# A change to a kernel

A Trainium2 kernel in raw Bass for eight cores. Each change is traced through the code before it is run; then its result is given, and at the end why.

## The inputs

From the reference program:

~~~python
D_MODEL = 1024
BATCH = 1
SEQ = 1024
DEPTH = 2
N_MIXERS = 3
ROPE_THETA = 500000.0
EPS = 1e-6
BLOCK = 128
A_HEADS = 16
A_KV_HEADS = 4
A_HEAD_DIM = D_MODEL // A_HEADS
A_ROT_DIM = A_HEAD_DIM // 4
A_WINDOW = 128
B_CONV_WIDTH = 3
C_HEADS = 16
C_NOPE_DIM = 64
C_ROPE_DIM = 32
C_V_DIM = 64
C_Q_RANK = 384
C_KV_RANK = 256
D_FF = ((8 * D_MODEL + 767) // 768) * 256
N_LAYERS_A = (DEPTH + N_MIXERS - 1) // N_MIXERS
N_LAYERS_B = (DEPTH + N_MIXERS - 2) // N_MIXERS
N_LAYERS_C = DEPTH // N_MIXERS
kernel_name = 'hybrid_swa_sink_shortconv_mla_swiglu'
_drawn_inputs = setup_inputs
def setup_inputs(seed: int = 0) -> dict:
    key = jax.random.key(seed)
    ks = jax.random.split(key, 24)
    d = D_MODEL
    out_scale = (2 * DEPTH) ** -0.5
    qkv_width = (A_HEADS + 2 * A_KV_HEADS) * A_HEAD_DIM
    dqk = C_NOPE_DIM + C_ROPE_DIM
    return {
        'x': _normal(ks[0], (BATCH, SEQ, d), 1.0),
        'positions': jax.random.randint(ks[1], (BATCH, 1), 0, 4096, dtype=jnp.int32) + jnp.arange(SEQ, dtype=jnp.int32)[None, :],
        'mix_norm': 1.0 + _normal(ks[2], (DEPTH, d), 0.02),
        'ffn_norm': 1.0 + _normal(ks[3], (DEPTH, d), 0.02),
        'a_w_qkv': _normal(ks[4], (N_LAYERS_A, d, qkv_width), d ** -0.5),
        'a_q_norm': 1.0 + _normal(ks[5], (N_LAYERS_A, A_HEAD_DIM), 0.02),
        'a_k_norm': 1.0 + _normal(ks[6], (N_LAYERS_A, A_HEAD_DIM), 0.02),
        'a_sinks': _normal(ks[7], (N_LAYERS_A, A_HEADS), 0.5),
        'a_w_o': _normal(ks[8], (N_LAYERS_A, A_HEADS * A_HEAD_DIM, d), (A_HEADS * A_HEAD_DIM) ** -0.5 * out_scale),
        'b_w_in': _normal(ks[9], (N_LAYERS_B, d, 3 * d), d ** -0.5),
        'b_conv_w': _normal(ks[10], (N_LAYERS_B, B_CONV_WIDTH, d), B_CONV_WIDTH ** -0.5),
        'b_w_out': _normal(ks[11], (N_LAYERS_B, d, d), d ** -0.5 * out_scale),
        'c_w_down': _normal(ks[12], (N_LAYERS_C, d, C_Q_RANK + C_KV_RANK + C_ROPE_DIM), d ** -0.5),
        'c_q_a_norm': 1.0 + _normal(ks[13], (N_LAYERS_C, C_Q_RANK), 0.02),
        'c_kv_a_norm': 1.0 + _normal(ks[14], (N_LAYERS_C, C_KV_RANK), 0.02),
        'c_w_q_up': _normal(ks[15], (N_LAYERS_C, C_Q_RANK, C_HEADS * dqk), C_Q_RANK ** -0.5),
        'c_w_kv_up': _normal(ks[16], (N_LAYERS_C, C_KV_RANK, C_HEADS * (C_NOPE_DIM + C_V_DIM)), C_KV_RANK ** -0.5),
        'c_q_norm': 1.0 + _normal(ks[17], (N_LAYERS_C, dqk), 0.02),
        'c_k_norm': 1.0 + _normal(ks[18], (N_LAYERS_C, dqk), 0.02),
        'c_w_o': _normal(ks[19], (N_LAYERS_C, C_HEADS * C_V_DIM, d), (C_HEADS * C_V_DIM) ** -0.5 * out_scale),
        'f_w_gate_up': _normal(ks[20], (DEPTH, d, 2 * D_FF), d ** -0.5),
        'f_w_down': _normal(ks[21], (DEPTH, D_FF, d), D_FF ** -0.5 * out_scale),
    }
def setup_inputs(seed=0):
    import zlib
    import numpy as np
    out = dict(_drawn_inputs(seed))
    spreads = {}
    factors = {'mix_norm': 3.528, 'ffn_norm': 4.784, 'a_q_norm': 8.0, 'a_k_norm': 8.0, 'a_sinks': 29.915}
    for name, (base, spread) in spreads.items():
        noise = np.random.default_rng([zlib.crc32(name.encode()), seed]).standard_normal(out[name].shape)
        drawn = base * np.exp(spread * noise) if base else spread * noise
        out[name] = jnp.asarray(drawn.astype(out[name].dtype))
    for name, factor in factors.items():
        out[name] = (out[name] * factor).astype(out[name].dtype)
    return out
~~~

## The kernel

This version passes the check below. Parts that the changes do not touch are left out, as marked.

~~~python
import concourse.bass as bass
import numpy as np
from concourse import mybir
F32 = mybir.dt.float32
F32R = mybir.dt.float32r
I32 = mybir.dt.int32
ALU = mybir.AluOpType
ACT = mybir.ActivationFunctionType
N_CORES = 8
P = 128
D = 1024
S = 1024
KT = D // P
OWN = S // N_CORES
CW = 3
HALO = CW - 1
EPS = 1e-6
FF = ((8 * D + 767) // 768) * 256
FF_TILES = FF // P
HQ, HKV, HD = 16, 4, 64
GRP = HQ // HKV
WINDOW = 128
ROT = HD // 4
THETA = 500000.0
NEG = -1e30
FULL = OWN + HALO
CTX = FULL + WINDOW
T_CTX, T_FULL, T_OWN = slice(0, CTX), slice(CTX - FULL, CTX), slice(CTX - OWN, CTX)
QB = FULL // 2
KB = QB + WINDOW - 1
KH = KB // 2
KEY0 = CTX - FULL - WINDOW + 1
KEY_TILES = [KEY0 + QB * qt + KH * kt for qt in range(2) for kt in range(2)]
PIECE = 2048
TV, TO = 2, 5
TQ = (0, 1, 3, 4)
PER_HALF = KT // 2
WARM = 4
N_UNITS = 8
GU0 = TO + 4
DN0 = GU0 + FF_TILES
CU = DN0 + FF_TILES // 2
BB = CU + KT
OUT = BB + KT // 2
GU1 = OUT + KT // 2
DN1 = GU1 + FF_TILES
N_PIECES = DN1 + FF_TILES // 2
PER_PIECE = PIECE // P
SLOTS = 13
RING = 4
AHEAD = RING
E_CU, E_BB = FF_TILES, FF_TILES + KT
MUL_FFN1, MUL_CONV = FF_TILES + KT // 2, FF_TILES
FF_PAIRS = FF_TILES // 2
G_MIX, G_FFN, G_CONV = 0, 2 * KT, 4 * KT
G_Q = G_CONV + CW * KT
G_K = G_Q + 1
G_SINK = G_K + 1
G_INV = G_SINK + 4 * N_UNITS
G_COLS = G_INV + 1
C_ID, C_PERM, C_ONE, C_HALF, C_MASK = 0, P, 2 * P, 2 * P + 1, 2 * P + 4
C_COLS = C_MASK + 2 * KB
HALF_X, HALF_W = PER_HALF * CTX, PER_HALF * 2 * P
FIRST_COLS = (HALF_W + HALF_X + G_COLS, HALF_W + HALF_X)
C_AT = (CTX + 7) // 8 * 8
SQ_STEPS = int(np.log2(KT))
ANGLE_STEPS = 12
ROUND = 1.5 * 2.0 ** 23
PI_IN = 3.1415925
PASSES = ((0, 0), (0, 1), (1, 0))
class Sums:
    def __init__(self, first, kt, stage, before, banks):
        self.first, self.kt, self.stage, self.before, self.banks = first, kt, stage, before, banks
        self.pieces = KT * kt // PER_PIECE
    def at_piece_end(self, m):
        return self.kt * (m + 1) % PER_PIECE == 0
    def ended(self, m):
        if self.at_piece_end(m):
            return True, self.first + self.kt * (m + 1) // PER_PIECE
        return False, self.before + sum(not self.at_piece_end(i) for i in range(m + 1))
    def tiles_of(self, i):
        return [m for m in range(KT) if (self.kt * (m + 1) - 1) // PER_PIECE == i]
SUMS_F0 = Sums(DN0, FF_TILES, 1, 0, (5, 6, 7))
OUT_AT = FF_TILES - KT
def parts_of(x, bits, n):
    out = []
    for _ in range(n):
        e = 2.0 ** (np.floor(np.log2(abs(x))) - bits + 1)
        out.append(np.round(x / e) * e)
        x -= out[-1]
    return out
TWO_PI = parts_of(2 * np.pi, 8, 4)
def head_of(i, t, half):
    return (2 * (i // 2) + half) * GRP + (i % 2) * 2 + t
def decoder_kernel(nc, ctx, t, out):
    base = (nc.sbuf_base + 127) // 128 * 128
    at = [0]
    def sb(name, shape, dt, over=None):
        size = int(np.prod(shape)) * 4
        offset = at[0] if over is None else over
        if over is None:
            at[0] += (size + 31) // 32 * 32
        return nc.alloc_sbuf_tensor_at(name, [P] + shape, dt, offset=int(base + offset))
    RAW = [sb(f"RAW{s}", [PIECE], F32) for s in range(SLOTS)]
    W_LO = [sb(f"W_LO{s}", [PIECE], F32R, over=4 * PIECE * s) for s in range(SLOTS)]
    W_HI = sb("W_HI", [RING, PIECE], F32R)
    first_at = []
    FIRST, XH, WK = [], [], []
# ... lines 109 to 113 left out
    GT = FIRST[0][:, HALF_W + HALF_X:HALF_W + HALF_X + G_COLS]
    xsq_at = at[0]
    XSQ = sb("XSQ", [KT, CTX], F32)
    PT = sb("PT", [3, 2, 4 * QB], F32, over=xsq_at)
    PAIR_ROW = (2 * CTX * 4 + 31) // 32 * 32
    h_at = at[0]
    H = sb("H", [KT, CTX], F32)
    HR = sb("HR", [2, KT, OWN], F32R, over=h_at)
    o_at = at[0]
    OH = sb("OH", [4, 2, FULL], F32)
    at[0] = o_at + 7424
    ROW = (CTX * 4 + 31) // 32 * 32
    ANG = sb("ANG", [2, CTX], F32, over=o_at)
    POSF, TURNS = sb("POSF", [CTX], F32, over=o_at + 3 * ROW), sb("TURNS", [CTX], F32, over=o_at + 4 * ROW)
    COS, SIN, RSB = sb("COS", [CTX], F32), sb("SIN", [CTX], F32), sb("RSB", [CTX], F32)
    TABLES = sb("TABLES", [C_AT + C_COLS], F32)
    CONST, POSI = TABLES[:, C_AT:C_AT + C_COLS], TABLES[:, 0:CTX].bitcast(I32)
    NEGS = sb("NEGS", [4 * N_UNITS], F32)
    FETCH = sb("FETCH", [1], F32)
    MH, NS = sb("MH", [12], F32), sb("NS", [2, 12], F32)
    NQ, NEGG = sb("NQ", [2], F32), sb("NEGG", [1], F32)
    KNS, QNS = sb("KNS", [2, 12], F32), sb("QNS", [4, 2, 8], F32)
    STAT = sb("STAT", [3, 5, 4], F32)
    attention = at[0]
    K2 = sb("K2", [2, CTX], F32, over=xsq_at + PAIR_ROW)
    KSQ = sb("KSQ", [2, CTX], F32, over=o_at + 5 * ROW)
    KG, K1, KR, VT = (sb(n, [2, CTX], F32) for n in "KG K1 KR VT".split())
    VTOK = sb("VTOK", [4, HKV * HD], F32, over=first_at[0])
    QSQ, Q1 = sb("QSQ", [2, 2, FULL], F32, over=first_at[1]), sb("Q1", [2, FULL], F32, over=first_at[1] + 4 * 4 * FULL)
    QG, Q2 = sb("QG", [2, 2, FULL], F32), sb("Q2", [2, FULL], F32)
    QR = sb("QR", [4, 2, FULL], F32)
    PR = sb("PR", [3, 4, KB], F32)
    at[0] = attention
    a_at = at[0]
    AR = sb("AR", [FF_TILES, 2, OWN], F32R)
    A = sb("A", [FF_TILES, FULL], F32, over=a_at)
    SUM = sb("SUM", [2, 2, FULL], F32)
    A32, SG = sb("A32", [2, 2, OWN], F32, over=first_at[0]), sb("SG", [2, 2 * OWN], F32, over=first_at[1])
    XT = sb("XT", [D], F32, over=xsq_at + PAIR_ROW)
    XSQ2 = sb("XSQ2", [D // 2], F32, over=xsq_at)
    SS = sb("SS", [2], F32)
    Y = sb("Y", [KT, OWN], F32, over=o_at)
    Z = sb("Z", [2, FULL], F32, over=first_at[1] + 2080)
    PS = nc.alloc_psum_tensor("PS", [P, 8, 512], F32)
    IDN, PERM = CONST[:, C_ID:C_ID + P], CONST[:, C_PERM:C_PERM + P]
    ONE, HALVES = CONST[:, C_ONE:C_ONE + 1], CONST[:, C_HALF:C_HALF + 2]
    def sem(name):
        return ctx.enter_context(nc.semaphore(name))
    first_in, k_used, zeros_set = [sem(f"first_in{h}") for h in range(2)], sem("k_used"), sem("zeros_set")
    stg = [sem(f"stg{s}") for s in range(SLOTS)]
    s_tables, s_out = sem("s_tables"), sem("s_out")
    w_hi, w_split, w_used = sem("w_hi"), sem("w_split"), sem("w_used")
    mh_set, ang, trig, negs = sem("mh_set"), sem("ang"), sem("trig"), sem("negs")
    n_sq, n_acc, n_ss, n_mean, n_pow, n_bc, n_rs, n_hi, n_lo = (sem("n_" + s) for s in "sq acc ss mean pow bc rs hi lo".split())
    k_g, k_sq, k_ss, k_mean, k_pow, k_bc, k_rot, k_1, k_2, k_t, k_r = (
        sem("k_" + s) for s in "g sq ss mean pow bc rot 1 2 t r".split())
    q_g, q_sq, q_ss, q_mean, q_pow, q_rot, q_1, q_2, q_r = (sem("q_" + s) for s in "g sq ss mean pow rot 1 2 r".split())
    v_ev, v_tr, v_tok = sem("v_ev"), sem("v_tr"), sem("v_tok")
    a_sc, a_ttr, a_nm, a_exp, a_den, a_inv, a_pn, a_pt, a_ptc, a_pv = (
        sem("a_" + s) for s in "sc ttr nm exp den inv pn pt ptc pv".split())
    o_out, o_sum, x_add = sem("o_out"), sem("o_sum"), sem("x_add")
    e_rs = sem("e_rs")
    silu_done, mul_done, act_hi, act_lo = sem("silu_done"), sem("mul_done"), sem("act_hi"), sem("act_lo")
    z_done, y_step, y_rs, d_done = sem("z_done"), sem("y_step"), sem("y_rs"), sem("d_done")
    xt_tr, xt_done, t_done, y_half, out_ready = sem("xt_tr"), sem("xt_done"), sem("t_done"), sem("y_half"), sem("out_ready")
    c_hi, c_lo, o_half, xt_sum, xn_tr, xt_sq = (sem(n) for n in "c_hi c_lo o_half xt_sum xn_tr xt_sq".split())
    S_BANKS, PT_BANKS, O_BANK = (0, 1), (4, 5), 6
    K_STATS, START_NORM = 2, 3
    Q_BANKS = (7, 6, 7, 3)
    OUT_BANKS = (2, 7, 3)
    OUT_TILES = (slice(0, 3), slice(3, 6), slice(6, KT))
    SETS = (0, 2, 5)
    XT_BANKS, N_BANKS = (7, 4), (4, 5)
    NORM_TOKENS = (T_CTX, T_FULL, T_FULL, T_OWN)
    NORM_GAIN = (G_MIX, G_FFN, G_MIX + KT, G_FFN + KT)
    NORM_BLOCKS = (3, 2, 2, 1)
    NORM_BANK = 4
    T_BANKS, Y_BANK = (4, 5), 6
    HALF_D = (slice(0, D // 2), slice(D // 2, D))
    KBLK = CTX // 3
    def sum_tile(k):
        return PS[:, N_BANKS[k // 2 % 2], k % 2 * P:(k % 2 + 1) * P]
    def x_of(k):
        return XH[k // PER_HALF][:, k % PER_HALF]
    def width(s):
        return s.stop - s.start
    def q_off(tile, qt):
        return tile * FULL + qt * QB
    def sync_program(sp):
        for h in range(2):
            sp.dma_start(FIRST[h][:], t[f"first{h}"]).then_inc(first_in[h], 16)
        sp.dma_start(TABLES[:], t["tables"]).then_inc(s_tables, 16)
        for p in range(N_PIECES):
            if p >= SLOTS:
                sp.wait_ge(w_used, p - SLOTS + 1)
            sp.dma_start(RAW[p % SLOTS][:], t["weights"][p]).then_inc(stg[p % SLOTS], 16)
        for h in range(2):
            sp.wait_ge(out_ready, h + 1)
            sp.dma_start(out[:, HALF_D[h]], XT[:, HALF_D[h]]).then_inc(s_out, 16)
        sp.wait_ge(s_out, 32)
    def tensor_program(pe):
        mm = nc.tensor.matmul
        def norm_stats(n):
            tok, nb = NORM_TOKENS[n], NORM_BLOCKS[n]
            w, bank = width(tok) // nb, NORM_BANK if n else START_NORM
            pe.wait_ge(n_acc, SQ_STEPS + (KT - 1) * n)
            for b in range(nb):
                c0 = tok.start + b * w
                i = mm(PS[0:w, bank, 400 + b:401 + b], XSQ[:, 0, c0:c0 + w], ONE, start=True, stop=True)
            if n == 0:
                for qt in range(2):
                    c0 = T_FULL.start + qt * QB
                    i = mm(PS[0:QB, bank, 404 + qt:405 + qt], XSQ[:, 0, c0:c0 + QB], ONE, start=True, stop=True)
            i.then_inc(n_ss, 1)
        def norm_spread(n):
            tok, nb = NORM_TOKENS[n], NORM_BLOCKS[n]
            w, bank = width(tok) // nb, NORM_BANK if n else START_NORM
            pe.wait_ge(n_pow, n + 1)
            for b in range(nb):
                i = mm(PS[:, bank, b * w:(b + 1) * w], NS[0:w, 1, b:b + 1].broadcast_to([w, P]), IDN[0:w, 0:w],
                       start=True, stop=True)
            i.then_inc(n_bc, 1)
        def product(p, bank, col, tok, fresh=None, at=0):
            n = width(tok)
            for k in range(KT):
                if fresh is not None:
                    pe.wait_ge(n_hi, KT * fresh + k + 1)
                c = k * 256 + col
                i = mm(PS[:, bank, at:at + n], RAW[p % SLOTS][:, c:c + P], H[:, k, tok], start=(k == 0), stop=(k == KT - 1))
            return i
        def down_part(sums, m, first, end, operand, n, ready):
            for k in range(first, end):
# ... lines 246 to 253 left out
                if q % PER_PIECE == PER_PIECE - 1:
                    i.then_inc(w_used, 1)
                elif k == sums.kt - 1:
                    i.then_inc(d_done, 1)
        def down(sums, operand, n, ready, first=0):
            for m in range(first, KT):
                if m >= 3:
                    pe.wait_ge(x_add, KT * sums.stage + m - 2)
                down_part(sums, m, 0, sums.kt, operand, n, ready)
        def loaded(p):
            pe.wait_ge(stg[p % SLOTS], 16 * (p // SLOTS + 1))
        def split(p):
            pe.wait_ge(w_split, p - OUT + 1)
        def keys():
            for k in range(KT):
                pe.wait_ge(n_hi, k + 1)
                if k % PER_HALF == 0:
                    pe.wait_ge(first_in[k // PER_HALF], 16)
                for tile in range(2):
                    i = mm(PS[:, tile, 0:CTX], WK[k // PER_HALF][:, k % PER_HALF, tile * P:(tile + 1) * P], H[:, k, T_CTX],
                           start=(k == 0), stop=(k == KT - 1))
            i.then_inc(k_used, 1)
        def keys_rotated():
            pe.wait_ge(s_tables, 16)
            pe.wait_ge(k_g, 1)
            for tile in range(2):
                i = mm(PS[:, PT_BANKS[tile], 0:CTX], PERM, KG[:, tile, :], start=True, stop=True)
            i.then_inc(k_rot, 1)
        def keys_stats():
            pe.wait_ge(k_sq, 1)
            for b in range(3):
                for tile in range(2):
                    c = 4 * b + 2 * tile
                    i = mm(PS[0:KBLK, K_STATS, c:c + 2], KSQ[:, tile, b * KBLK:(b + 1) * KBLK], HALVES, start=True, stop=True)
            i.then_inc(k_ss, 1)
        def keys_spread():
            pe.wait_ge(k_2, 1)
            pe.wait_ge(k_pow, 1)
            for tile in range(2):
                for b in range(3):
                    for half in range(2):
                        c = 4 * b + 2 * tile + half
                        f = KNS[0:KBLK, 1, c:c + 1].broadcast_to([KBLK, HD])
                        i = mm(PS[HD * half:HD * half + HD, PT_BANKS[tile], b * KBLK:(b + 1) * KBLK], f, IDN[0:KBLK, 0:KBLK],
                               start=True, stop=True)
            i.then_inc(k_bc, 1)
        def queries(i, tile):
            if tile == 0:
                loaded(TQ[i])
                if i == 2:
                    pe.wait_ge(q_2, 1)
                    pe.wait_ge(q_mean, 1)
                if i == 3:
                    pe.wait_ge(v_tok, 1)
            m = product(TQ[i], Q_BANKS[i], tile * P, T_FULL, at=tile * FULL)
            if tile:
                m.then_inc(w_used, 1)
        def queries_rotated(i):
            pe.wait_ge(q_g, i + 1)
            pe.wait_ge(q_sq, i + 1)
            mm(PS[:, Q_BANKS[i], 0:2 * FULL], PERM, QG[:, i % 2, :, :].rearrange("p t n -> p (t n)"),
               start=True, stop=True).then_inc(q_rot, 1)
            for qt in range(2):
                for tile in range(2):
                    c = 400 + 4 * qt + 2 * tile
                    m = mm(PS[0:QB, Q_BANKS[i], c:c + 2], QSQ[:, i % 2, tile, qt * QB:(qt + 1) * QB], HALVES, start=True, stop=True)
            m.then_inc(q_ss, 1)
        def context_values(tile):
            if tile == 0:
                loaded(TV)
                pe.wait_ge(k_mean, 1)
            else:
                pe.wait_ge(n_rs, 1)
            for k in range(KT):
                c = k * 256 + tile * P
                i = mm(PS[:, 2 + tile, 0:CTX], RAW[TV][:, c:c + P], H[:, k, T_CTX], start=(k == 0), stop=(k == KT - 1))
            if tile:
                i.then_inc(w_used, 1)
        def values_transposed():
            pe.wait_ge(v_ev, 1)
            for j, c0 in enumerate(KEY_TILES):
                for tile in range(2):
                    c = (j % 2) * 256 + tile * P
                    i = nc.tensor.transpose(PS[0:KH, 2 + j // 2, c:c + P], VT[:, tile, c0:c0 + KH], IDN)
            i.then_inc(v_tr, 1)
# ... lines 339 to 351 left out
        def probs_transposed(u):
            pe.wait_ge(a_pn, u + 1)
            if u:
                pe.wait_ge(a_ptc, u)
            for half in range(2):
                for qt in range(2):
                    for kt in range(2):
                        c = (2 * qt + kt) * QB
                        m = nc.tensor.transpose(PS[0:KH, PT_BANKS[half], c:c + QB],
                                                PR[0:QB, u % 3, 2 * half + qt, kt * KH:(kt + 1) * KH], IDN[0:QB, 0:QB])
            m.then_inc(a_pt, 1)
        def values(u):
            i, tile = u // 2, u % 2
            pe.wait_ge(a_ptc, u + 1)
            if u == 0:
                pe.wait_ge(v_tok, 1)
                pe.wait_ge(q_2, 2)
                pe.wait_ge(q_mean, 2)
            elif tile == 0:
                pe.wait_ge(o_out, i)
            for qt in range(2):
                for kt in range(2):
                    for half in range(2):
                        j, g = 2 * qt + kt, 2 * (i // 2) + half
                        m = mm(PS[HD * half:HD * half + HD, O_BANK, q_off(tile, qt):q_off(tile, qt) + QB],
                               VTOK[0:KH, j, HD * g:HD * g + HD], PT[0:KH, u % 3, half, j * QB:(j + 1) * QB],
                               start=(kt == 0), stop=(kt == 1))
            m.then_inc(a_pv, 1)
        def attended(i, first, end):
            if first == 0:
                loaded(TO + i)
                pe.wait_ge(o_out, i + 1)
            for m in range(first, end):
                b = m // 3
                if i == 0 and b and m % 3 == 0:
                    pe.wait_ge(q_2, 2 + b)
                    pe.wait_ge(q_mean, 2 + b)
                for t in range(2):
                    c, at = t * D + m * P, m % 3 * FULL
                    j = mm(PS[:, OUT_BANKS[b], at:at + FULL], RAW[(TO + i) % SLOTS][:, c:c + P], OH[:, i, t, :],
                           start=(i == 0 and t == 0 and m % 3 == 0), stop=(i == 3 and t == 1 and m in (2, 5, KT - 1)))
                if m == KT - 1:
                    j.then_inc(w_used, 1)
                elif i == 3 and m in (2, 5):
                    j.then_inc(o_sum, 1)
        pe.wait_ge(zeros_set, 1)
        zeros = PR[:, 0, :, :].rearrange("p a b -> p (a b)")
        for i in range(WARM):
            mm(PS[:, 7, :], zeros[:, 0:P], zeros[:, 0:4 * P], start=True, stop=True)
        keys()
        queries(0, 0)
        keys_rotated()
        keys_stats()
        norm_stats(0)
        queries(0, 1)
        queries(1, 0)
        queries_rotated(0)
        keys_spread()
        queries(1, 1)
        norm_spread(0)
        scores(0)
        context_values(0)
        queries_rotated(1)
        scores(1)
        context_values(1)
        probs_transposed(0)
        scores(2)
# ... lines 419 to 457 left out
        def gated(p, e, cols, tok, norm=None, between=None):
            loaded(p)
            if e >= E_BB + 3:
                pe.wait_ge(mul_done, MUL_CONV + e - E_BB - 2)
            elif e >= 3:
                pe.wait_ge(e_rs, e - 2)
            product(p, SETS[e % 3], cols[0], tok, norm)
            if between:
                between()
            product(p, SETS[e % 3] + 1, cols[1], tok).then_inc(w_used, 1)
        def own_transposed():
            pe.wait_ge(n_rs, 3)
            for m in range(KT):
                i = nc.tensor.transpose(PS[:, XT_BANKS[m // 4], m % 4 * P:(m % 4 + 1) * P], x_of(m)[:, T_OWN], IDN)
            i.then_inc(xt_tr, 1)
        def gated_tiles(first, e, count, tok, norm=None):
            for j in range(count):
                beside = (lambda: norm_stats(norm), lambda: norm_spread(norm))[j - 1] if norm and 1 <= j < 3 else None
                if norm == 2 and j == KT // 2:
                    beside = own_transposed
                gated(first + j, e + j, (0, P), tok, norm if j == 0 else None, beside)
        gated_tiles(GU0, 0, FF_TILES, T_FULL, 1)
        pe.wait_ge(e_rs, FF_TILES - 1)
        down(SUMS_F0, lambda k: A[:, k, :], FULL, lambda k: (mul_done, k + 1))
        gated_tiles(CU, E_CU, KT, T_FULL, 2)
        gated_tiles(BB, E_BB, KT // 2, T_OWN)
        def weight(p, w):
            return W_LO[p % SLOTS][:] if w else W_HI[:, (p - OUT) % RING, :]
        def sum_transposed(h):
            pe.wait_ge(xt_sum, h + 1)
            pe.wait_ge(*((xt_done, 2), (n_lo, 4))[h])
            for k in range(4 * h, 4 * h + 4):
                i = nc.tensor.transpose(sum_tile(k), XT[:, k * P:(k + 1) * P], IDN)
            i.then_inc(xn_tr, 1)
        pe.wait_ge(mul_done, MUL_CONV + 3)
        for c in range(4):
            h, p = c // 2, OUT + c
            split(p)
            for k in range(4 * (c % 2), 4 * (c % 2) + 4):
                if h == 0:
                    pe.wait_ge(c_lo, k // 2 + 1)
                for w, a in PASSES:
                    at = k % 4 * (D // 2)
                    i = mm(PS[:, Y_BANK + h, :], AR[:, OUT_AT + k, a, :], weight(p, w)[:, at:at + D // 2],
                           start=(k == 0 and (w, a) == PASSES[0]), stop=(k == KT - 1 and (w, a) == PASSES[-1]))
            i.then_inc(w_used, 1)
            if c == 2:
                sum_transposed(0)
        def inner_transposed(q):
            pe.wait_ge(mul_done, MUL_FFN1 + q + 1)
            if q == 0:
                pe.wait_ge(n_mean, 4)
            if q >= 2:
                pe.wait_ge(act_lo, q - 1)
            for f in range(2):
                i = nc.tensor.transpose(PS[:, T_BANKS[q % 2], f * P:(f + 1) * P], A32[:, q % 2, f, :], IDN)
            i.then_inc(t_done, 1)
        def pair_half(p, q, h):
            split(p)
            if q >= 4 and h == 0:
                pe.wait_ge(mul_done, MUL_FFN1 + q - 3)
            for k in range(KT // 2 * h, KT // 2 * (h + 1)):
                if q == 0:
                    pe.wait_ge(n_lo, k + 1)
                for w, a in PASSES:
                    c = 4 * P * (k % (KT // 2))
                    i = mm(PS[:, q % 4, :], HR[:, a, k, :], weight(p, w)[:, c:c + 4 * P],
                           start=(k == 0 and (w, a) == PASSES[0]), stop=(k == KT - 1 and (w, a) == PASSES[-1]))
            i.then_inc(w_used, 1)
        pair_half(GU1, 0, 0)
        sum_transposed(1)
        pair_half(GU1 + 1, 1, 0)
        pair_half(GU1 + 2, 0, 1)
        pair_half(GU1 + 3, 1, 1)
        inner_transposed(0)
        for q in range(2, FF_PAIRS):
            for h in range(2):
                pair_half(GU1 + 2 * q + h, q, h)
                if h == 0:
                    inner_transposed(q - 1)
        for n in range(FF_TILES // 2):
            p = DN1 + n
            split(p)
            last = n == FF_TILES // 2 - 1
            for f, h in [(0, 0), (1, 0), (0, 1), (1, 1)]:
                k = 2 * n + f
                pe.wait_ge(act_lo, n + 1)
                for w, a in PASSES:
                    c = f * D + h * (D // 2)
                    i = mm(PS[:, Y_BANK + h, :], AR[:, k, a, :], weight(p, w)[:, c:c + D // 2],
                           start=(k == 0 and (w, a) == PASSES[0]), stop=(k == FF_TILES - 1 and (w, a) == PASSES[-1]))
                if last and (f, h) == (1, 0):
                    i.then_inc(y_half, 1)
            i.then_inc(w_used, 1)
            if n == 0:
                inner_transposed(FF_PAIRS - 1)
    def scalar_program(act):
        def op(dst, src, f=ACT.Copy, **kw):
            return nc.scalar.activation(dst, src, f, **kw)
        def split_hi(p):
            if p >= N_PIECES:
                return
            act.wait_ge(stg[p % SLOTS], 16 * (p // SLOTS + 1))
            if p >= OUT + RING:
                act.wait_ge(w_used, p - RING + 1)
            op(W_HI[:, (p - OUT) % RING, :], RAW[p % SLOTS][:]).then_inc(w_hi, 1)
        def operand_hi(n, k):
            tok, g = NORM_TOKENS[n], NORM_GAIN[n] + k
            x = sum_tile(k) if n == 3 else x_of(k)[:, tok]
            op(HR[:, 0, k, :] if n == 3 else H[:, k, tok], x, scale=GT[:, g:g + 1]).then_inc(n_hi, 1)
        def factors(n):
            act.wait_ge(n_bc, n + 1)
            op(RSB[:, NORM_TOKENS[n]], PS[:, NORM_BANK if n else START_NORM, 0:width(NORM_TOKENS[n])]).then_inc(n_rs, 1)
        def down(sums):
            for i in range(sums.pieces):
                for m in sums.tiles_of(i):
                    act.wait_ge(x_add, KT * sums.stage + m + 1)
                    operand_hi(sums.stage + 1, m)
        act.wait_ge(mh_set, 1)
        op(FETCH[:], MH[:, 0:1])
        for h in range(2):
            act.wait_ge(first_in[h], 16)
            for k in range(PER_HALF * h, PER_HALF * (h + 1)):
                operand_hi(0, k)
        def queries_taken(i):
            act.wait_ge(w_used, TQ[i] + 1)
            if i == 0:
                act.wait_ge(negs, 2)
            if i >= 2:
                act.wait_ge(q_rot, i - 1)
                act.wait_ge(q_1, i - 1)
                act.wait_ge(q_ss, i - 1)
            q = PS[:, Q_BANKS[i], 0:2 * FULL].rearrange("p (t n) -> p t n", t=2)
            op(QG[:, i % 2, :, :], q, scale=NEGG[:]).then_inc(q_g, 1)
            op(QSQ[:, i % 2, :, :], q, ACT.Square).then_inc(q_sq, 1)
        act.wait_ge(k_used, 1)
        op(KG[:], PS[:, 0:2, 0:CTX], scale=GT[:, G_K:G_K + 1]).then_inc(k_g, 1)
        op(KSQ[:], PS[:, 0:2, 0:CTX], ACT.Square).then_inc(k_sq, 1)
# ... lines 596 to 602 left out
        def values_taken():
            act.wait_ge(v_tr, 1)
            op(VTOK[0:KH, :, :].rearrange("p (a b) n -> p a (b n)", a=2), PS[0:KH, 2:4, :]).then_inc(v_tok, 1)
        def exponentials(u):
            act.wait_ge(a_nm, u + 1)
            for j in range(4):
                op(PR[0:QB, u % 3, j, :], PR[0:QB, u % 3, j, :], ACT.Exp, scale=-1.0, bias=STAT[0:QB, u % 3, 0, j:j + 1],
                   accum_out=STAT[0:QB, u % 3, 2, j:j + 1])
            op(STAT[0:QB, u % 3, 3, :], STAT[0:QB, u % 3, 1, :], ACT.Exp).then_inc(a_exp, 1)
        def probs_taken(u):
            act.wait_ge(a_pt, u + 1)
            if u >= 3:
                act.wait_ge(a_pv, u - 2)
            op(PT[0:KH, u % 3, :, :], PS[0:KH, PT_BANKS[0]:PT_BANKS[1] + 1, 0:4 * QB]).then_inc(a_ptc, 1)
        def out_taken(i):
            act.wait_ge(a_pv, 2 * i + 2)
            op(OH[:, i, :, :], PS[:, O_BANK, 0:2 * FULL].rearrange("p (t n) -> p t n", t=2)).then_inc(o_out, 1)
# ... lines 620 to 654 left out
        def first_tap(j):
            act.wait_ge(z_done, j + 1)
            if j:
                act.wait_ge(y_step, CW * j)
            op(Y[:, j, :], Z[:, j % 2, 0:OWN], scale=GT[:, G_CONV + j:G_CONV + j + 1]).then_inc(y_step, 1)
        for j in range(KT):
# ... lines 661 to 664 left out
            if j == KT // 2 + 1:
                act.wait_ge(xt_tr, 1)
                for h in range(2):
                    op(XT[:, HALF_D[h]], PS[:, XT_BANKS[h], :]).then_inc(xt_done, 1)
            if j >= KT - 2:
                split_hi(OUT + j - (KT - 2))
        first_tap(KT - 1)
        def conv_hi(c):
            act.wait_ge(mul_done, MUL_CONV + c + 1)
            op(AR[:, OUT_AT + 2 * c:OUT_AT + 2 * c + 2, 0, :], A[:, 2 * c:2 * c + 2, 0:OWN]).then_inc(c_hi, 1)
        def sum_squared(h):
            act.wait_ge(xt_sum, h + 1)
            op(XSQ2[:], XT[:, HALF_D[h]], ACT.Square, scale=D ** -0.5, accum_out=SS[:, h:h + 1]).then_inc(xt_sq, 1)
        def normed_hi(h):
            act.wait_ge(xn_tr, h + 1)
            for k in range(4 * h, 4 * h + 4):
                operand_hi(3, k)
        split_hi(OUT + 2)
        conv_hi(0)
        split_hi(OUT + 3)
        conv_hi(1)
        conv_hi(2)
        conv_hi(3)
        split_hi(GU1)
        split_hi(GU1 + 1)
        sum_squared(0)
        normed_hi(0)
        split_hi(GU1 + 2)
        split_hi(GU1 + 3)
        normed_hi(1)
        sum_squared(1)
        def transposed_hi(q):
            act.wait_ge(t_done, q + 1)
            op(AR[:, 2 * q:2 * q + 2, 0, :], PS[:, T_BANKS[q % 2], 0:2 * P].rearrange("p (f n) -> p f n", f=2)).then_inc(act_hi, 1)
        act.wait_ge(n_pow, 4)
        for q in range(FF_PAIRS):
            p = GU1 + 2 * q
            if q:
                split_hi(p + AHEAD)
                transposed_hi(q - 1)
            act.wait_ge(w_used, p + (2 if q else 3))
            if q >= 2:
                act.wait_ge(mul_done, MUL_FFN1 + q - 1)
            op(SG[:, q % 2, :], PS[:, q % 4, 0:2 * P], ACT.Silu, scale=NS[:, 1, 0:1]).then_inc(silu_done, 1)
            if q == 0:
                split_hi(p + AHEAD)
            split_hi(p + 1 + AHEAD)
        for n in range(FF_TILES // 2):
            split_hi(DN1 + n + AHEAD)
            if n == 0:
                transposed_hi(FF_PAIRS - 1)
    def vector_program(dve):
        tt, ts, stt = nc.vector.tensor_tensor, nc.vector.tensor_scalar, nc.vector.scalar_tensor_tensor
        def split_lo(p):
            if p >= N_PIECES:
                return
            dve.wait_ge(w_hi, p - OUT + 1)
            tt(W_LO[p % SLOTS][:], RAW[p % SLOTS][:], W_HI[:, (p - OUT) % RING, :].bitcast(F32), ALU.subtract).then_inc(w_split, 1)
        def norm_mean(n):
            nb = NORM_BLOCKS[n]
            w = width(NORM_TOKENS[n]) // nb
            dve.wait_ge(n_ss, n + 1)
            bank = NORM_BANK if n else START_NORM
            i = ts(NS[0:w, 0, 0:nb], PS[0:w, bank, 400:400 + nb], 1.0 / D, EPS, ALU.mult, ALU.add)
            if n == 0:
                i = ts(NQ[0:QB, :], PS[0:QB, bank, 404:406], 1.0 / D, EPS, ALU.mult, ALU.add)
            i.then_inc(n_mean, 1)
        def operand_lo(k):
            g = NORM_GAIN[3] + k
            dve.wait_ge(n_hi, KT * 3 + k // 2 * 2 + 2)
            stt(HR[:, 1, k, :], sum_tile(k), GT[:, g:g + 1], HR[:, 0, k, :].bitcast(F32), ALU.mult, ALU.subtract).then_inc(n_lo, 1)
        dve.wait_ge(first_in[0], 16)
        ts(NEGS[:], GT[:, G_SINK:G_SINK + 4 * N_UNITS], -1.0, None, ALU.mult).then_inc(negs, 1)
        ts(NEGG[:], GT[:, G_Q:G_Q + 1], -1.0, None, ALU.mult).then_inc(negs, 1)
        r, quarter = ANG[:, 0, :], ANG[:, 1, :]
        reduction = [lambda: nc.vector.tensor_copy(POSF[:], POSI[:]),
                     lambda: ts(r, POSF[:], GT[:, G_INV:G_INV + 1], None, ALU.mult),
                     lambda: ts(TURNS[:], r, 1 / (2 * np.pi), None, ALU.mult),
                     lambda: ts(TURNS[:], TURNS[:], ROUND, None, ALU.add),
                     lambda: ts(TURNS[:], TURNS[:], -ROUND, None, ALU.add)]
        for part in TWO_PI:
            reduction.append(lambda part=part: stt(r, TURNS[:], -float(part), r, ALU.mult, ALU.add))
# ... lines 747 to 750 left out
        def reduce_angles():
            for i in range(ANGLE_STEPS):
                if i:
                    dve.wait_ge(ang, i)
                reduction[i]().then_inc(ang, 1)
# ... lines 756 to 758 left out
        while half > 1:
# ... lines 760 to 762 left out
            else:
                dve.wait_ge(n_acc, int(np.log2(KT // half)) - 1)
            tt(XSQ[:, 0:half, :], XSQ[:, 0:half, :], XSQ[:, half:2 * half, :], ALU.add).then_inc(n_acc, 1)
        def keys_sine():
            dve.wait_ge(trig, 2)
            dve.wait_ge(k_rot, 1)
            tt(K2[:], PS[:, PT_BANKS[0]:PT_BANKS[1] + 1, 0:CTX], SIN[:].unsqueeze(1).broadcast_to([P, 2, CTX]),
               ALU.mult).then_inc(k_2, 1)
        def keys_mean():
            dve.wait_ge(n_mean, 1)
            dve.wait_ge(k_ss, 1)
            by_block = "p (b c) -> p b c"
            stt(KNS[0:KBLK, 0, :].rearrange(by_block, b=3), NS[0:KBLK, 0, 0:3].unsqueeze(2).broadcast_to([KBLK, 3, 4]), HD * EPS,
                PS[0:KBLK, K_STATS, 0:12].rearrange(by_block, b=3), ALU.mult, ALU.add).then_inc(k_mean, 1)
        def keys_added():
            dve.wait_ge(k_1, 1)
            dve.wait_ge(k_2, 1)
            tt(K1[:], K1[:], K2[:], ALU.add).then_inc(k_t, 1)
        def keys_normed():
            dve.wait_ge(k_t, 1)
            dve.wait_ge(k_bc, 1)
            stt(KR[:], K1[:], float(HD ** 0.5), PS[:, PT_BANKS[0]:PT_BANKS[1] + 1, 0:CTX], ALU.mult, ALU.mult).then_inc(k_r, 1)
        def queries_sine(i):
            dve.wait_ge(q_ss, i + 1)
            if i:
                dve.wait_ge(q_r, i)
            tt(Q2[:], PS[:, Q_BANKS[i], 0:2 * FULL].rearrange("p (t n) -> p t n", t=2),
               SIN[:, T_FULL].unsqueeze(1).broadcast_to([P, 2, FULL]), ALU.mult).then_inc(q_2, 1)
        def queries_mean(i):
            by_block = "p (b c) -> p b c"
            stt(QNS[0:QB, i, 0, :].rearrange(by_block, b=2), NQ[0:QB, :].unsqueeze(2).broadcast_to([QB, 2, 4]), HD * EPS,
                PS[0:QB, Q_BANKS[i], 400:408].rearrange(by_block, b=2), ALU.mult, ALU.add).then_inc(q_mean, 1)
        def queries_added(i):
            dve.wait_ge(q_1, i + 1)
            dve.wait_ge(q_2, i + 1)
            tt(QR[:, i, :, :], Q1[:], Q2[:], ALU.add).then_inc(q_r, 1)
        def queries_finished(i):
            queries_sine(i)
            queries_mean(i)
            queries_added(i)
        def context_scaled():
            dve.wait_ge(w_used, TV + 1)
            dve.wait_ge(n_rs, 1)
            tt(VT[:], PS[:, 2:4, 0:CTX], RSB[:].unsqueeze(1).broadcast_to([P, 2, CTX]), ALU.mult).then_inc(v_ev, 1)
        keys_sine()
        norm_mean(0)
# ... lines 809 to 812 left out
        def masked(u):
# ... lines 814 to 826 left out
            dve.wait_ge(a_ttr, 4 * (u + 1))
            tt(STAT[0:QB, u % 3, 1, :], STAT[0:QB, u % 3, 0, :], NEGS[0:QB, 4 * u:4 * u + 4], ALU.subtract).then_inc(a_nm, 1)
        def denominators(u):
            dve.wait_ge(a_exp, u + 1)
            tt(STAT[0:QB, u % 3, 2, :], STAT[0:QB, u % 3, 2, :], STAT[0:QB, u % 3, 3, :], ALU.add).then_inc(a_den, 1)
            dve.wait_ge(a_den, u + 1)
            nc.vector.reciprocal(STAT[0:QB, u % 3, 4, :], STAT[0:QB, u % 3, 2, :]).then_inc(a_inv, 1)
# ... lines 834 to 850 left out
        def down(sums, tok):
            n = width(tok)
            for i in range(sums.pieces):
                for m in sums.tiles_of(i):
                    piece_ended, count = sums.ended(m)
                    dve.wait_ge(w_used if piece_ended else d_done, count)
                    tt(x_of(m)[:, tok], x_of(m)[:, tok], PS[:, sums.banks[m % 3], 0:n], ALU.add).then_inc(x_add, 1)
        def scaled(p, e, norm=None):
            if norm:
                dve.wait_ge(n_rs, norm + 1)
            dve.wait_ge(w_used, p + 1)
            tt(SUM[:, e % 2, :, :], PS[:, SETS[e % 3]:SETS[e % 3] + 2, 0:FULL],
               RSB[:, T_FULL].unsqueeze(1).broadcast_to([P, 2, FULL]), ALU.mult).then_inc(e_rs, 1)
        for b, tiles in enumerate(OUT_TILES):
            dve.wait_ge(*((o_sum, 1), (o_sum, 2), (w_used, TO + 4))[b])
            for h in range(2):
                ms = [m for m in range(tiles.start, tiles.stop) if m // PER_HALF == h]
                if ms:
                    x = XH[h][:, ms[0] % PER_HALF:ms[-1] % PER_HALF + 1, T_FULL]
                    at, n = ms[0] % 3 * FULL, len(ms)
                    tt(x, x, PS[:, OUT_BANKS[b], at:at + n * FULL].rearrange("p (m n) -> p m n", n=FULL), ALU.add).then_inc(x_add, n)
        norm_mean(1)
        for j in range(FF_TILES):
            if j >= 2:
                dve.wait_ge(mul_done, j - 1)
            scaled(GU0 + j, j, 1 if j == 0 else None)
            dve.wait_ge(silu_done, j + 1)
            tt(A[:, j, :], SG[:, j % 2, 0:FULL], SUM[:, j % 2, 1, :], ALU.mult).then_inc(mul_done, 1)
        down(SUMS_F0, T_FULL)
        norm_mean(2)
        def taps(j):
            for i in range(1, CW):
                dve.wait_ge(y_step, CW * j + i)
                tap = GT[:, G_CONV + i * KT + j:G_CONV + i * KT + j + 1]
                stt(Y[:, j, :], Z[:, j % 2, i:i + OWN], tap, Y[:, j, :], ALU.mult, ALU.add).then_inc(y_step, 1)
        for j in range(KT):
            if j >= 2:
                dve.wait_ge(z_done, j - 1)
            scaled(CU + j, E_CU + j, 2 if j == 0 else None)
            if j:
                taps(j - 1)
            if j >= KT - 2:
                split_lo(OUT + j - (KT - 2))
        def conv_lo(c):
            dve.wait_ge(c_hi, c + 1)
            tt(AR[:, OUT_AT + 2 * c:OUT_AT + 2 * c + 2, 1, :], A[:, 2 * c:2 * c + 2, 0:OWN],
               AR[:, OUT_AT + 2 * c:OUT_AT + 2 * c + 2, 0, :].bitcast(F32), ALU.subtract).then_inc(c_lo, 1)
        for c in range(KT // 2):
            if c == 0:
                taps(KT - 1)
            dve.wait_ge(w_used, BB + c + 1)
            dve.wait_ge(y_rs, 2 * c + 2)
            b = SETS[(E_BB + c) % 3]
            tt(A[:, 2 * c:2 * c + 2, 0:OWN], PS[:, b:b + 2, 0:OWN], Y[:, 2 * c:2 * c + 2, :], ALU.mult).then_inc(mul_done, 1)
            if c < 2:
                split_lo(OUT + 2 + c)
            conv_lo(c)
        def summed(h):
            dve.wait_ge(w_used, OUT + 2 * h + 2)
            tt(XT[:, HALF_D[h]], XT[:, HALF_D[h]], PS[:, Y_BANK + h, :], ALU.add).then_inc(xt_sum, 1)
        dve.wait_ge(xt_done, 2)
        split_lo(GU1)
        summed(0)
        for k in range(4):
            operand_lo(k)
        split_lo(GU1 + 1)
        summed(1)
        split_lo(GU1 + 2)
        for k in range(4, KT):
            operand_lo(k)
        split_lo(GU1 + 3)
        dve.wait_ge(xt_sq, 2)
        ts(NS[:, 0, 0:1], SS[:, 0:1], SS[:, 1:2], EPS, ALU.add, ALU.add).then_inc(n_mean, 1)
        def transposed_lo(q):
            dve.wait_ge(act_hi, q + 1)
            tt(AR[:, 2 * q:2 * q + 2, 1, :], PS[:, T_BANKS[q % 2], 0:2 * P].rearrange("p (f n) -> p f n", f=2),
               AR[:, 2 * q:2 * q + 2, 0, :].bitcast(F32), ALU.subtract).then_inc(act_lo, 1)
        for q in range(FF_PAIRS):
            p = GU1 + 2 * q
            if q:
                split_lo(p + AHEAD)
                transposed_lo(q - 1)
            dve.wait_ge(silu_done, FF_TILES + q + 1)
            if q >= 2:
                dve.wait_ge(t_done, q - 1)
            stt(A32[:, q % 2, :, :].rearrange("p f n -> p (f n)"), PS[:, q % 4, 2 * P:4 * P], NS[:, 1, 0:1], SG[:, q % 2, :],
                ALU.mult, ALU.mult).then_inc(mul_done, 1)
            if q == 0:
                split_lo(p + AHEAD)
            split_lo(p + 1 + AHEAD)
        for n in range(FF_TILES // 2):
            split_lo(DN1 + n + AHEAD)
            if n == 0:
                transposed_lo(FF_PAIRS - 1)
        for h in range(2):
            dve.wait_ge(*((y_half, 1), (w_used, N_PIECES))[h])
            tt(XT[:, HALF_D[h]], XT[:, HALF_D[h]], PS[:, Y_BANK + h, :], ALU.add).then_inc(out_ready, 1)
    def pool_program(pool):
        tt, ts = nc.gpsimd.tensor_tensor, nc.gpsimd.tensor_scalar
        nc.gpsimd.memset(PR[:, 0, 0:3, :], 0.0).then_inc(zeros_set, 1)
        nc.gpsimd.memset(MH[:], -0.5).then_inc(mh_set, 1)
        pool.wait_ge(mh_set, 1)
        def squares(n, k):
            tok = NORM_TOKENS[n]
            tt(XSQ[:, k, tok], x_of(k)[:, tok], x_of(k)[:, tok], ALU.mult).then_inc(n_sq, 1)
        def norm_pow(n):
            nb = NORM_BLOCKS[n]
            w = width(NORM_TOKENS[n]) // nb
            pool.wait_ge(n_mean, n + 1)
            tt(NS[0:w, 1, 0:nb], NS[0:w, 0, 0:nb], MH[0:w, 0:nb], ALU.pow).then_inc(n_pow, 1)
        for h in range(2):
            pool.wait_ge(first_in[h], 16)
            for k in range(PER_HALF * h, PER_HALF * (h + 1)):
                squares(0, k)
        def queries_cosine(i):
            pool.wait_ge(q_g, i + 1)
            if i:
                pool.wait_ge(q_r, i)
            tt(Q1[:], QG[:, i % 2, :, :], COS[:, T_FULL].unsqueeze(1).broadcast_to([P, 2, FULL]), ALU.mult).then_inc(q_1, 1)
        def queries_power(i):
            pool.wait_ge(q_mean, i + 1)
            tt(QNS[0:QB, i, 1, :], QNS[0:QB, i, 0, :], MH[0:QB, 0:8], ALU.pow).then_inc(q_pow, 1)
        def normed(u):
            pool.wait_ge(a_inv, u + 1)
            tt(PR[0:QB, u % 3, :, :], PR[0:QB, u % 3, :, :], STAT[0:QB, u % 3, 4, :].unsqueeze(2).broadcast_to([QB, 4, KB]),
               ALU.mult).then_inc(a_pn, 1)
        pool.wait_ge(k_g, 1)
        pool.wait_ge(trig, 2)
        tt(K1[:], KG[:], COS[:].unsqueeze(1).broadcast_to([P, 2, CTX]), ALU.mult).then_inc(k_1, 1)
        pool.wait_ge(k_mean, 1)
        tt(KNS[0:KBLK, 1, :], KNS[0:KBLK, 0, :], MH[0:KBLK, :], ALU.pow).then_inc(k_pow, 1)
        queries_cosine(0)
        norm_pow(0)
# ... lines 984 to 996 left out
        def down_squares(stage):
            n, tok = stage + 1, NORM_TOKENS[stage + 1]
            for m in range(KT):
                pool.wait_ge(x_add, KT * stage + m + 1)
                squares(n, m)
                if m:
                    pool.wait_ge(n_sq, KT * n + m + 1)
                    if m > 1:
                        pool.wait_ge(n_acc, SQ_STEPS + (KT - 1) * (n - 1) + m - 1)
                    tt(XSQ[:, 0, tok], XSQ[:, 0, tok], XSQ[:, m, tok], ALU.add).then_inc(n_acc, 1)
            norm_pow(stage + 1)
        down_squares(0)
        down_squares(1)
        def conv_scaled(j):
            pool.wait_ge(y_step, CW * (j + 1))
            tt(Y[:, j, :], Y[:, j, :], RSB[:, T_OWN], ALU.mult).then_inc(y_rs, 1)
        for j in range(KT):
            e = E_CU + j
            pool.wait_ge(e_rs, e + 1)
            if j >= 2:
                pool.wait_ge(y_step, CW * (j - 1))
            tt(Z[:, j % 2, :], SUM[:, e % 2, 0, :], SUM[:, e % 2, 1, :], ALU.mult).then_inc(z_done, 1)
            if j:
                conv_scaled(j - 1)
# ... lines 1021 to 1028 left out
def by_rows(w):
    return w.reshape(-1, P, w.shape[1]).transpose(1, 0, 2).reshape(P, -1)
def in_turn(w):
    tiles = w.reshape(-1, P, KT, P).transpose(1, 2, 0, 3).reshape(P, -1)
    return list(tiles.reshape(P, -1, PIECE).transpose(1, 0, 2))
def weight_pieces(a_w_qkv, a_w_o, b_w_in, b_w_out, f_w_gate_up, f_w_down):
    pieces = [None] * N_PIECES
    def cols(w, at, n):
        return w[:, at:at + n]
    wqkv, wo, win, wout = a_w_qkv[0], a_w_o[0], b_w_in[0], b_w_out[0]
# ... lines 1039 to 1051 left out
        at = (GU1 + q, GU1 + q + 2) if q < 2 else (GU1 + 2 * q, GU1 + 2 * q + 1)
# ... lines 1053 to 1063 left out
def frequencies():
    c = np.zeros((P, 1), np.float32)
    inv = np.float32(THETA) ** (-np.arange(0, ROT, 2, dtype=np.float32) / np.float32(ROT))
    for head in range(0, P, HD):
        c[head:head + ROT, 0] = np.tile(inv, 2)
    return c
# ... lines 1070 to 1084 left out
def kernel(x, positions, mix_norm, ffn_norm, a_w_qkv, a_q_norm, a_k_norm, a_sinks, a_w_o, b_w_in, b_conv_w, b_w_out,
# ... lines 1086 to 1092 left out
    twice = lambda a: np.tile(asnp(a)[0], 2)[:, None]
    sinks = [asnp(a_sinks)[0, head_of(u // 2, u % 2, half)] for u in range(N_UNITS) for half in range(2) for _ in range(2)]
    params = np.concatenate([by_part(mix_norm), by_part(ffn_norm), by_part(b_conv_w), twice(a_q_norm), twice(a_k_norm),
                             np.tile(np.stack(sinks)[None, :], (P, 1)), frequencies()], 1)
    before = CTX - OWN
# ... lines 1098 to 1112 left out
    tensors = {name: nc.dram_tensor("in_" + name, a.shape, mybir.dt.from_np(a.dtype), kind="ExternalInput").ap()
               for name, a in maps[0].items()}
    out = nc.dram_tensor("out_x", (OWN, D), F32, kind="ExternalOutput").ap()
# ... lines 1116 to 1121 left out
~~~

## The check

Each version is built for the chip and then run in the instruction-level simulator with its race detector on. The run must end, and the outputs must be finite and agree with the reference within bounds. A version can fail by a data race, a semaphore race, a deadlock, NaN or inf, wrong values, a read of memory that it has not written, or a refusal by the build. The simulator fills memory that was never written with NaN and refuses most reads of bytes that still belong to an earlier tile.

## Change 1, to the kernel above

~~~diff
--- before.py
+++ after.py
@@ -35,7 +35,7 @@
 TV, TO = 2, 5
 TQ = (0, 1, 3, 4)
 PER_HALF = KT // 2
-WARM = 4
+EARLY = 4
 N_UNITS = 8
 GU0 = TO + 4
 DN0 = GU0 + FF_TILES
@@ -46,9 +46,9 @@
 DN1 = GU1 + FF_TILES
 N_PIECES = DN1 + FF_TILES // 2
 PER_PIECE = PIECE // P
-SLOTS = 13
-RING = 4
-AHEAD = RING
+SLOTS = 12
+RING = 5
+AHEAD = RING - 1
 E_CU, E_BB = FF_TILES, FF_TILES + KT
 MUL_FFN1, MUL_CONV = FF_TILES + KT // 2, FF_TILES
 FF_PAIRS = FF_TILES // 2
@@ -159,7 +159,7 @@
     ONE, HALVES = CONST[:, C_ONE:C_ONE + 1], CONST[:, C_HALF:C_HALF + 2]
     def sem(name):
         return ctx.enter_context(nc.semaphore(name))
-    first_in, k_used, zeros_set = [sem(f"first_in{h}") for h in range(2)], sem("k_used"), sem("zeros_set")
+    first_in, k_used = [sem(f"first_in{h}") for h in range(2)], sem("k_used")
     stg = [sem(f"stg{s}") for s in range(SLOTS)]
     s_tables, s_out = sem("s_tables"), sem("s_out")
     w_hi, w_split, w_used = sem("w_hi"), sem("w_split"), sem("w_used")
@@ -206,6 +206,8 @@
         for p in range(N_PIECES):
             if p >= SLOTS:
                 sp.wait_ge(w_used, p - SLOTS + 1)
+            elif p >= EARLY:
+                sp.wait_ge(w_used, p - EARLY + 1)
             sp.dma_start(RAW[p % SLOTS][:], t["weights"][p]).then_inc(stg[p % SLOTS], 16)
         for h in range(2):
             sp.wait_ge(out_ready, h + 1)
@@ -394,10 +396,6 @@
                     j.then_inc(w_used, 1)
                 elif i == 3 and m in (2, 5):
                     j.then_inc(o_sum, 1)
-        pe.wait_ge(zeros_set, 1)
-        zeros = PR[:, 0, :, :].rearrange("p a b -> p (a b)")
-        for i in range(WARM):
-            mm(PS[:, 7, :], zeros[:, 0:P], zeros[:, 0:4 * P], start=True, stop=True)
         keys()
         queries(0, 0)
         keys_rotated()
@@ -683,9 +681,9 @@
         conv_hi(0)
         split_hi(OUT + 3)
         conv_hi(1)
+        split_hi(GU1)
         conv_hi(2)
         conv_hi(3)
-        split_hi(GU1)
         split_hi(GU1 + 1)
         sum_squared(0)
         normed_hi(0)
@@ -700,13 +698,14 @@
         for q in range(FF_PAIRS):
             p = GU1 + 2 * q
             if q:
-                split_hi(p + AHEAD)
+                if q > 1:
+                    split_hi(p + AHEAD)
                 transposed_hi(q - 1)
             act.wait_ge(w_used, p + (2 if q else 3))
             if q >= 2:
                 act.wait_ge(mul_done, MUL_FFN1 + q - 1)
             op(SG[:, q % 2, :], PS[:, q % 4, 0:2 * P], ACT.Silu, scale=NS[:, 1, 0:1]).then_inc(silu_done, 1)
-            if q == 0:
+            if q < 2:
                 split_hi(p + AHEAD)
             split_hi(p + 1 + AHEAD)
         for n in range(FF_TILES // 2):
@@ -905,11 +904,12 @@
             if c < 2:
                 split_lo(OUT + 2 + c)
             conv_lo(c)
+            if c == 1:
+                split_lo(GU1)
         def summed(h):
             dve.wait_ge(w_used, OUT + 2 * h + 2)
             tt(XT[:, HALF_D[h]], XT[:, HALF_D[h]], PS[:, Y_BANK + h, :], ALU.add).then_inc(xt_sum, 1)
         dve.wait_ge(xt_done, 2)
-        split_lo(GU1)
         summed(0)
         for k in range(4):
             operand_lo(k)
@@ -928,14 +928,15 @@
         for q in range(FF_PAIRS):
             p = GU1 + 2 * q
             if q:
-                split_lo(p + AHEAD)
+                if q > 1:
+                    split_lo(p + AHEAD)
                 transposed_lo(q - 1)
             dve.wait_ge(silu_done, FF_TILES + q + 1)
             if q >= 2:
                 dve.wait_ge(t_done, q - 1)
             stt(A32[:, q % 2, :, :].rearrange("p f n -> p (f n)"), PS[:, q % 4, 2 * P:4 * P], NS[:, 1, 0:1], SG[:, q % 2, :],
                 ALU.mult, ALU.mult).then_inc(mul_done, 1)
-            if q == 0:
+            if q < 2:
                 split_lo(p + AHEAD)
             split_lo(p + 1 + AHEAD)
         for n in range(FF_TILES // 2):
@@ -947,7 +948,6 @@
             tt(XT[:, HALF_D[h]], XT[:, HALF_D[h]], PS[:, Y_BANK + h, :], ALU.add).then_inc(out_ready, 1)
     def pool_program(pool):
         tt, ts = nc.gpsimd.tensor_tensor, nc.gpsimd.tensor_scalar
-        nc.gpsimd.memset(PR[:, 0, 0:3, :], 0.0).then_inc(zeros_set, 1)
         nc.gpsimd.memset(MH[:], -0.5).then_inc(mh_set, 1)
         pool.wait_ge(mh_set, 1)
         def squares(n, k):
~~~

### Trace

1. The hunks in order.
- `WARM` becomes `EARLY = 4`.
- `SLOTS` goes 13 to 12, `RING` 4 to 5, and `AHEAD` stays 4 (`RING - 1`). This touches RAW, W_LO, W_HI and `stg`.
- The semaphore `zeros_set` goes.
- sync: pieces below SLOTS and from EARLY on wait on `w_used`.
- tensor: the wait on `zeros_set` and four matmuls from PR into bank 7 go.
- scalar: `split_hi(GU1)` moves between `conv_hi(1)` and `conv_hi(2)`; at q = 1 the first split moves behind the Silu.
- vector: `split_lo(GU1)` moves to the end of trip c == 1; the q = 1 split moves the same way.
- pool: the memset of `PR[:, 0, 0:3, :]` goes.

2. Constants: FF = 2816, FF_TILES = 22, GU0 = 9, DN0 = 31, CU = 42, BB = 50, OUT = 54, GU1 = 58, DN1 = 80, N_PIECES = 91. RAW shrinks by 2048 * 4 = 8192 bytes and W_HI grows by 8192 bytes. Both are allocated first, so every later offset and the total stay put. `over=4 * PIECE * s` still lands W_LO{s} on RAW{s}.

3. Can the throttle on early loads deadlock? Piece 4 waits for `w_used` 1, piece 5 for 2, piece 8 for 5, piece 11 for 8; piece 12 then waits for 1, already met. The tensor queue consumes piece 0 in `queries(0, 1)`, 1 in `queries(1, 1)`, 2 in `context_values(1)`, then 3 and 4, then 5 to 8 in `attended`. The left-out part of that sequence is bounded by `act.wait_ge(w_used, TQ[i] + 1)` and `(w_used, TO + 4)`, which require that numbering. Loading piece k needs only piece k-4 consumed. Piece 0 is among the four unthrottled loads, and the `keys` weights come through `first_in`. No cycle.

4. RAW reuse. Piece p waits for `w_used` p-11, so piece p-12 in the same slot has been consumed. Piece 58 goes to slot 10 and waits for 47; its target is 16 * (58 // 12 + 1) = 80. Users take the slot as `p % SLOTS` and the target as `p // SLOTS + 1`. Could two DMAs count on one `stg` at once? Piece 70 waits for `w_used` 59, which follows the matmuls of 58, which follow `split(58)`, which follows `w_hi` and so the `stg` wait. The Trainium skill's DMA page warns about in-flight DMAs sharing a semaphore; here the second starts only after the first is fully counted and used. The slot expression in `down_part` is left out.

5. W_HI ring of five. The write for p carries `if p >= OUT + RING: act.wait_ge(w_used, p - RING + 1)`. Piece 58 takes fresh ring slot 4 without a wait. Piece 59 (slot 0) waits for 55, so 54 is consumed; 63 (slot 4) waits for 59, so 58 is consumed. The vector read of the old tile is covered too, since the matmul of p-5 waited for `w_split` p-5-53. `weight` indexes with the same `(p - OUT) % RING`.

6. Do the two split sequences stay in numeric order, as the counters require? Scalar: 54, 55 in the conv loop, 56, 57, 58, 59, 60, 61; q = 0 gives 62, 63; q = 1 skips the front call and gives 64, 65 behind Silu; q = 2 gives 66 in front and 67 behind; q = 10 gives 82, 83; the last loop gives 84 to 90, and later numbers return. Vector: 54, 55, then 56 at c = 0, 57 and 58 at c = 1, then 59, 60, 61, then the same loop. No number is missed or doubled.

7. Does moving piece 58 forward block the conv stage? The vector queue at c = 1 now waits for `w_hi` 5. The scalar queue reaches `split_hi(58)` after `conv_hi(1)`, which needs `mul_done` 24, incremented before that vector wait. The scalar also needs DMA 58, hence `w_used` 47, meaning piece 46 in the CU stage, already behind: at c = 1 the vector queue waited for `w_used` 52. The vector queue then reaches c = 2 and gives `mul_done` 25, which the tensor queue awaits before OUT. Open.

8. `split_hi(59)` needs piece 54 consumed. That needs `mul_done` 25, `w_split` 1 and `c_lo` 2; `conv_lo(1)` precedes the new `split_lo(58)`. Piece 55 needs `c_lo` 4, fed by `conv_hi(3)`, which lies before `split_hi(59)`. Then `summed(0)` needs `w_used` 56, independent of 59. `split_hi(60)` and `(61)` need 56 and 57, both reached before `sum_transposed(1)`. `summed(1)` needs 58 and sits after `split_lo(59)`, whose hi half was already queued. The chain runs forward.

9. FFN trips. q = 0: the Silu waits for `w_used` 61 (58, 59, 60 consumed), all split in the prologue; 62 and 63 need 58 and 59. q = 1: `transposed_hi(0)` waits for `t_done` 1, issued after piece 61, already split. The Silu waits for 62; the matmul queue can meanwhile use 62 and 63, then stops at most in `inner_transposed(1)` for `mul_done` 28, given by vector trip q = 1 before `split_lo(64)`. q = 2: `split_hi(66)` needs 62, the Silu needs 64, and pieces 62 and 63 are split. q = 6, p = 70: 74 needs 70, the Silu needs 72, and pieces 70 and 71 were split two trips back. q = 10: 82 needs 78, the Silu 80, 83 needs 79. Tail n = 0: 84 needs 80, then `transposed_hi(10)` waits for `t_done` 11, behind piece 80, which is split. n = 6: piece 90 needs 86, consumed with `act_lo` up to 7. No cycle.

10. The looser ring waits drop edges that older code had. Does an access lean on one? `normed_hi(0)` overwrites H through HR but waits for `xn_tr` 1, after all matmuls on H. The bank 4 and 5 reuse is guarded by `(n_lo, 4)`, `n_lo` 8 through `pair_half`, and `act_lo`. Bank 0 for q = 0 was last read in conv trip c = 3, covered by `c_lo` 4. A32 has `t_done`, SG has `mul_done`, bank q % 4 has `mul_done` 26+q-3. At q = 1 the vector read of bank 4 follows `act_hi` 1. None rests on a split wait.

11. Removed memset: does anyone else need zeros in PR? It covered only ring entry 0, parts 0 to 2; part 3 and entries 1 and 2 are read by the same `exponentials` and `probs_transposed` lines without it. QB = 65, KB = 192, KH = 96, and reads stay in rows 0:65, columns 0:192. The `masked` writer is partly left out, but it must fill those others unaided. `MH` keeps its own `mh_set`.

12. Removed matmuls: bank 7 starts unwritten. `queries(0, 0)` starts with `start=(k == 0)` over columns 0 to 129, tile 1 fills 130 to 259, and the statistics fill 400 to 407; readers take exactly those. `attended` opens each bank with its own start, and the Trainium skill's PSUM page says this clears the bits of the whole bank in the written quadrants. The removed wait ordered only the zero reads; `keys` has `n_hi` and `first_in`.

13. Weighed: no fault remains. The riskiest new access is the scalar write of W_HI for piece 58 ahead of `conv_hi(2)` with no `w_used` wait; ring slot 4 is fresh, and 63 returns to it behind `act.wait_ge(w_used, p - RING + 1)`. The forecast is a pass, with left-out lines as the remaining risk.

Verdict before the run: it passes the check (chance of passing: 93 in 100).

### Result

The version passed the check.

## Why change 1 passed

A near version read memory that it had not written, or went out of bounds:

~~~text
RuntimeError: Attempt to read data for sbuf tensor W_LO2_63 (id: 20) accessed memory that's potentially conflicting with
  - RAW2_51 (line 103, 
~~~

From that version to this one (the hunks that bear on the fault; 6 others are left out):

~~~diff
--- before.py
+++ after.py
@@ -49,5 +49,5 @@
 SLOTS = 12
 RING = 5
-AHEAD = RING
+AHEAD = RING - 1
 E_CU, E_BB = FF_TILES, FF_TILES + KT
 MUL_FFN1, MUL_CONV = FF_TILES + KT // 2, FF_TILES
~~~

The easiest place to break is the numbering of the splits. `split(p)` waits only for a count, `pe.wait_ge(w_split, p - OUT + 1)`, so every piece from 54 to 90 must be split once and in order; this rule comes from the code. The straight-line calls end at `split_hi(GU1 + 3)`, piece 61. At q = 0, p = 58, `AHEAD = RING - 1` gives 62 and 63; q = 1 gives 64 and 65, q = 2 gives 66 and 67, and the tail ends at 90.

In the near version `AHEAD = RING` was 5 with the same calls. Trip q = 0 then split 63 and 64, and nothing split 62. The ninth `w_split` increment came from piece 63, so `split(62)`, which needs 9, passed. Piece 62 lies in slot 62 % 12 = 2, and no earlier split piece uses that slot. The matmul therefore read W_LO2 over bytes that belonged to RAW2. This matches the message's W_LO2 against RAW2; that the reader was piece 62's matmul is likely, since the message names no piece.

W_HI holds: the write for p waits for `w_used` p - 4, so piece p - 5 is consumed. Piece 58 takes unused ring slot 4.

On a chip. No chip run of this version is shown, and a pass in the simulator leaves that open.

The trace in hindsight. The forecast was right, and step 6 decided it by listing the pieces on both queues without a gap.

Step 9 has two false details. "the matmul queue can meanwhile use 62 and 63, then stops": `inner_transposed(1)` stands between the two halves, so only 62 can run before its wait for `mul_done` 28. "consumed with `act_lo` up to 7": piece 90 waits for `w_used` 86, that is pieces up to 85, and piece 85 (n = 5) needs `act_lo` 6. Neither changes the result.

Step 7 ended open, step 8 followed the chain, and the run settles it. Steps 3, 4 and 11 leaned in part on left-out lines (the tensor sequence, `down_part`, `masked`); the pass settles these for the simulator.

To carry over. When a ring depth or lookahead constant changes in a kernel that waits on split counts, list the pieces produced by the straight-line calls and the first loop trips: a skipped piece need not stall at its own wait, because the next piece's increment can satisfy its count.
